# A change to a kernel

A Trainium2 kernel in Tile for eight cores. Each change is traced through the code before it is run; then its result is given, and at the end why.

## The inputs

From the reference program:

~~~python
D_MODEL = 1024
BATCH = 1
SEQ = 2048
DEPTH = 1
W_A = D_MODEL // 2
CONV_A_WIDTH = 31
DIFF_HEAD_DIM = 64
N_DIFF_HEADS = 4
W_B = N_DIFF_HEADS * 2 * DIFF_HEAD_DIM
W_C = D_MODEL // 2
CONV_C_WIDTH = 3
N_BRANCH = 3
Q_BLOCK = 128
NORM_EPS = 1e-6
SUBLN_EPS = 1e-5
SPLIT_SIZES = (W_A, W_A, W_A,
               W_B, W_B, W_B, W_B,
               W_C, W_C, W_C, W_C,
               N_BRANCH * D_MODEL)
N_IN = sum(SPLIT_SIZES)
SPLIT_IDX = tuple(int(i) for i in np.cumsum(SPLIT_SIZES)[:-1])
kernel_name = "hybrid_conformer_diffattn_shortconv_gated"
_drawn_inputs = setup_float32
def setup_float32(seed: int = 0) -> dict:
    key = jax.random.key(0)
    ks = jax.random.split(key, 20)
    f32 = jnp.float32
    nrm = lambda k, shape, scale: jax.random.normal(k, shape, f32) * scale
    return {
        "x": jax.random.normal(ks[0], (BATCH, SEQ, D_MODEL), f32),
        "norm_g": 1.0 + nrm(ks[1], (DEPTH, D_MODEL), 0.05),
        "w_in": nrm(ks[2], (DEPTH, D_MODEL, N_IN), D_MODEL ** -0.5),
        "gate_b": nrm(ks[3], (DEPTH, N_BRANCH * D_MODEL), 0.02),
        "conv_a_w": nrm(ks[4], (DEPTH, CONV_A_WIDTH, W_A), CONV_A_WIDTH ** -0.5),
        "conv_a_b": nrm(ks[5], (DEPTH, W_A), 0.02),
        "ln_a_g": 1.0 + nrm(ks[6], (DEPTH, W_A), 0.05),
        "ln_a_b": nrm(ks[7], (DEPTH, W_A), 0.02),
        "w_a_out": nrm(ks[8], (DEPTH, W_A, D_MODEL), W_A ** -0.5),
        "lam_q1": nrm(ks[9], (DEPTH, DIFF_HEAD_DIM), 0.1),
        "lam_k1": nrm(ks[10], (DEPTH, DIFF_HEAD_DIM), 0.1),
        "lam_q2": nrm(ks[11], (DEPTH, DIFF_HEAD_DIM), 0.1),
        "lam_k2": nrm(ks[12], (DEPTH, DIFF_HEAD_DIM), 0.1),
        "subln_g": 1.0 + nrm(ks[13], (DEPTH, 2 * DIFF_HEAD_DIM), 0.05),
        "w_b_out": nrm(ks[14], (DEPTH, W_B, D_MODEL), W_B ** -0.5),
        "conv_c_w": nrm(ks[15], (DEPTH, CONV_C_WIDTH, W_C), CONV_C_WIDTH ** -0.5),
        "w_c_out": nrm(ks[16], (DEPTH, W_C, D_MODEL), W_C ** -0.5),
        "w_o": nrm(ks[17], (DEPTH, D_MODEL, D_MODEL), D_MODEL ** -0.5),
        "final_g": 1.0 + nrm(ks[18], (D_MODEL,), 0.05),
    }
def setup_float32(seed=0):
    import zlib
    import numpy as np
    out = dict(_drawn_inputs(seed))
    spreads = {}
    factors = {'gate_b': 8.0,
     'conv_a_b': 8.0,
     'ln_a_g': 5.205,
     'ln_a_b': 24.757,
     'lam_q1': 30.025,
     'lam_k1': 44.299,
     'lam_k2': 34.584,
     'subln_g': 4.714,
     'lam_q2': 8.0}
    for name, (base, spread) in spreads.items():
        noise = np.random.default_rng([zlib.crc32(name.encode()), seed]).standard_normal(out[name].shape)
        drawn = base * np.exp(spread * noise) if base else spread * noise
        out[name] = __import__('jax').numpy.asarray(drawn.astype(out[name].dtype))
    for name, factor in factors.items():
        out[name] = (out[name] * factor).astype(out[name].dtype)
    return out
def setup_inputs():
    return {k: jnp.asarray(v).astype(jnp.bfloat16) for k, v in setup_float32(0).items()}
~~~

## The kernel

This version passes the check below. Parts that the changes do not touch are left out, as marked.

~~~python
from concourse import mybir
import concourse.bass as bass
from concourse.masks import make_identity
BF = mybir.dt.bfloat16
F32 = mybir.dt.float32
AX = mybir.AxisListType
AF = mybir.ActivationFunctionType
ALU = mybir.AluOpType
NEG = -1.0e30
G = [list(range(8))]
SHARD = ("core_a", "core_b", "hbm")
PE_ = mybir.EngineType.PE
ACT_ = mybir.EngineType.Activation
DVE_ = mybir.EngineType.DVE
DEPTH = 3
FILL = 42
def input_shard_spec():
    return {
        "x": (None, SHARD, None),
        "conv_a_w": (None, None, SHARD),
    }
def kernel(tc, ins, outs):
    nc = tc.nc
    with (
        tc.sbuf_pool(name="const", bufs=1) as cp,
        tc.sbuf_pool(name="wseg", bufs=7) as wp,
        tc.sbuf_pool(name="tmp", bufs=2) as tp,
        tc.sbuf_pool(name="tmpa", bufs=4) as ta,
        tc.sbuf_pool(name="pexp", bufs=4) as xp,
        tc.psum_pool(name="pmm", bufs=2) as pmm,
        tc.psum_pool(name="ps1", bufs=1) as ps1,
        tc.psum_pool(name="ps2", bufs=2) as ps2,
        tc.psum_pool(name="po", bufs=2) as pop,
        tc.sbuf_pool(name="shared", bufs=1) as sp,
        tc.sbuf_pool(name="evp", bufs=2) as ep,
    ):
        steps = body(tc, nc, ins, outs[0], cp, wp, tp, ta, xp, pmm, ps1, ps2, pop, sp, ep)
        with tc.manual_schedule(engines={PE_, DVE_, ACT_}):
            next(steps)
        with tc.manual_schedule(engines={PE_}):
            env = next(steps)
        with tc.manual_schedule(engines={PE_, DVE_, ACT_}):
            finish_t1(tc, env)
def body(tc, nc, ins, out, cp, wp, tp, ta, xp, pmm, ps1, ps2, pop, sp, ep):
    V, S, P, T = nc.vector, nc.scalar, nc.gpsimd, nc.tensor
    xt = cp.tile([128, 2, 1024], BF, name="xt")
    nc.sync.dma_start(out=xt[:, 0, :], in_=ins["x"][0, 0:128, :])
    ng = cp.tile([128, 8], BF, name="ng")
# ... lines 49 to 51 left out
    def after(i, j):
        tc.add_manual_dep(i.ins, j.ins.name, mybir.DependencyInfo(mybir.DependencyClass.Sync, mybir.DependencyReason.DATA), reason="order")
    def load(o, i):
        ld = nc.sync.dma_start(out=o, in_=i).ins
        depth = DEPTH if len(loads) >= 12 else 6
        if len(loads) >= depth:
            tc.add_manual_dep(ld, loads[-depth].name, mybir.DependencyInfo(mybir.DependencyClass.Sync, mybir.DependencyReason.DATA), reason="bounded prefetch")
        loads.append(ld)
    def load_seg(s, n=4):
        w = wp.tile([128, 8, 512], BF, name="wseg")
        src = ins["w_in"][0, :, s * 512:(s + 1) * 512].rearrange("(p k) c -> p k c", k=8)
        for h in range(0, 8, n):
            load(w[:, h:h + n], src[:, h:h + n])
        return w
    def load_out(n):
        w = wp.tile([128, 4, 1024], BF, name="wseg")
        pat = "(b p) d -> p b d" if n == "w_b_out" else "(p b) d -> p b d"
        src = ins[n][0].rearrange(pat, b=4)
        for h in range(2):
            load(w[:, 2 * h:2 * h + 2], src[:, 2 * h:2 * h + 2])
        return w
# ... lines 73 to 75 left out
    mhalf = cp.tile([128, 1], F32, name="mhalf")
    P.memset(mhalf[:], -0.5)
    half = cp.tile([128, 1], F32, name="half")
    P.memset(half[:], 0.5)
    warm = cp.tile([128, 1], F32, name="warm")
    S.activation(warm[:], mhalf[:], AF.Exp)
    ident = cp.tile([128, 128], BF, name="ident")
    P.memset(ident[:], 0.0)
    identd = P.affine_select(out=ident[:], in_=ident[:], compare_op=ALU.not_equal, fill=1.0, base=0, pattern=[[-1, 128]], channel_multiplier=1)
    QT = cp.tile([65, 2048], BF, name="QT")
    KT = cp.tile([65, 2048], BF, name="KT")
    QT2 = cp.tile([128, 2048], BF, name="QT2")
    KT2 = cp.tile([128, 2048], BF, name="KT2")
    VV = cp.tile([128, 16, 129], BF, name="VV")
    wt = cp.tile([128, 512], BF, name="wt")
# ... lines 91 to 93 left out
    rx = cp.tile([128, 4, 260], BF, name="rx")
    V.memset(rx[:, :, 0:4], 0.0)
    hr = cp.tile([128, 9, 8], BF, name="hr")
    V.memset(hr[:, 0:1, :], 0.0)
    mcols = []
    for j in range(4):
        mc = cp.tile([128, 65], BF, name=f"mcol{j}")
        V.memset(mc[:], 0.0)
        mcols.append(mc)
    def rsq(o, i, pr=slice(0, 128)):
        n = i.shape[1]
        return P.tensor_tensor(out=o[pr], in0=i[pr], in1=mhalf[pr].to_broadcast([pr.stop - pr.start, n]), op=ALU.pow)
    def keep_warm(n):
        wm = ps1.tile([128, 2, 512], F32, name="s1")
        for _ in range(n):
            T.matmul(wm[:, 0, :], ident[:], wt[:], start=True, stop=True)
    keep_warm(4)
    hT = cp.tile([128, 8, 256], BF, name="hT")
    hraw = sp.tile([128, 8, 256], BF, name="hraw", tag="shA")
    junk = sp.tile([128, 2, 1024], BF, name="junk", tag="shB")
    ss = cp.tile([128, 2], F32, name="ss")
    ng32 = cp.tile([128, 8], F32, name="ng32")
    V.tensor_copy(ng32[:], ng[:])
    id32 = cp.tile([128, 128], F32, name="id32")
    V.tensor_copy(id32[:], ident[:])
    pts = [pmm.tile([128, 4, 256], BF, name="mm") for _ in range(2)]
    for kh in range(2):
        for t in range(2):
            for k in range(4):
                T.transpose(pts[kh][:, k, t * 128:(t + 1) * 128], xt[:, t, kh * 4 + k:1024:8], ident[:])
    V.tensor_tensor(out=hraw[:, 0:4, :], in0=pts[0][:], in1=ng[:, 0:4].unsqueeze(2).to_broadcast([128, 4, 256]), op=ALU.mult)
    for k in range(4):
        S.activation(hraw[:, 4 + k, :], pts[1][:, k, :], AF.Copy, scale=ng32[:, 4 + k:5 + k])
    V.scalar_tensor_tensor(out=junk[:, 0, :], in0=xt[:, 0, :], scalar=1.0, in1=xt[:, 0, :], op0=ALU.mult, op1=ALU.mult, accum_out=ss[:, 0:1])
    S.activation(junk[:, 1, :], xt[:, 1, :], AF.Square, accum_out=ss[:, 1:2])
    rs = cp.tile([128, 2], F32, name="rs")
    V.tensor_scalar(out=rs[:], in0=ss[:], scalar1=1.0 / 1024, scalar2=1e-6, op0=ALU.mult, op1=ALU.add)
    rsq(rs, rs)
    rsb = []
    for t in range(2):
        rb = tp.tile([128, 128], F32, name="rb")
        P.tensor_copy(rb[:], rs[:, t:t + 1].to_broadcast([128, 128]))
        rsb.append(rb)
    pair = cp.tile([128, 2, 64], F32, name="pair")
    for n in range(2):
        P.tensor_tensor(out=pair[:, n, :], in0=id32[:, 0:64], in1=id32[:, 64:128], op=ALU.add)
    twoid = cp.tile([128, 128], BF, name="twoid")
    P.tensor_tensor(out=twoid[:], in0=ident[:], in1=ident[:], op=ALU.add)
    def proj(ps, w, cols, rhs=None):
        for k in range(8):
            T.matmul(ps, w[:, k, cols], hT[:, k, :] if rhs is None else hT[:, k, rhs], start=(k == 0), stop=(k == 7))
    def blk(b):
        return slice(b, 512, 4)
    qs = sp.tile([128, 4, 256], BF, name="qs", tag="shC")
    ks = sp.tile([128, 4, 256], BF, name="ks", tag="shD")
    vs = sp.tile([128, 2, 8, 128], BF, name="vs", tag="shB")
    rsp = ps1.tile([128, 2, 512], F32, name="s1")
    rsf = cp.tile([128, 256], F32, name="rsf")
    for s, dst in ((3, qs), (4, ks)):
        if s == 3:
            pss = [ps2.tile([128, 2, 256], F32, name="s2", tag="s2") for _ in range(2)]
        else:
            pss = [pmm.tile([128, 2, 256], F32, name="mm") for _ in range(2)]
        kss = ((0, 1), (2, 3), (4, 5, 6, 7)) if s == 3 else ((0, 1, 2, 3), (4, 5, 6, 7))
        for kk in kss:
            for b in range(4):
                if s == 4 and kk[0] == 0 and b == 1:
                    for t in range(2):
                        T.matmul(rsp[:, 0, t * 128:(t + 1) * 128], rsb[t][:], id32[:], start=True, stop=True)
                    S.copy(rsf[:], rsp[:, 0, 0:256])
                    for b2 in range(2):
# ... lines 165 to 173 left out
        V.tensor_tensor(out=hT[:, 4:8, :], in0=hraw[:, 4:8, :], in1=rsf[:].unsqueeze(1).to_broadcast([128, 4, 256]), op=ALU.mult)
    for t in range(2):
        ps = ps2.tile([128, 512], F32, name="s2", tag="s2")
# ... lines 177 to 180 left out
    with tc.collective(replica_groups=G, shared_outs=[QT[0:64, :], KT[0:64, :], QT2[64:128, :], KT2[64:128, :], VV[:, :, 0:128]], sems=5) as cc:
        i0 = cc.remote_dma_broadcast_einops(QT[0:64, :].rearrange("p (r t) -> p r t", r=8), qs[:], remote_sem=cc.sems[0], rearrange="R (S c) b t -> S (b c) R t", sizes={"c": 16})
# ... lines 183 to 185 left out
        i2 = cc.remote_dma_broadcast_einops(VV[:, :, 0:128], vs[:].rearrange("p t s e -> p t (s e)"), remote_sem=cc.sems[2], rearrange="R p t (S e) -> S p (R t) e")
        cc.wait_inc(cc.sems[0], i0, acquire=[QT[0:64, :]])
        cc.wait_inc(cc.sems[1], i1, acquire=[KT[0:64, :]])
        cc.wait_inc(cc.sems[3], i3, acquire=[QT2[64:128, :]])
        cc.wait_inc(cc.sems[4], i4, acquire=[KT2[64:128, :]])
        cc.wait_inc(cc.sems[2], i2, acquire=[VV[:, :, 0:128]])
    par = cp.tile([128, 48], F32, name="par")
    hgb = cp.tile([128, 24], F32, name="hgb")
    maskq = cp.tile([128, 128], BF, name="maskq")
    P.memset(maskq[:], 0.0)
    P.affine_select(out=maskq[:], in_=maskq[:], compare_op=ALU.is_ge, fill=NEG, base=0, pattern=[[-1, 128]], channel_multiplier=1)
    maskk = cp.tile([128, 128], BF, name="maskk")
    P.memset(maskk[:], 0.0)
    P.affine_select(out=maskk[:], in_=maskk[:], compare_op=ALU.is_ge, fill=NEG, base=0, pattern=[[1, 128]], channel_multiplier=-1)
    onesm = cp.tile([128, 128], BF, name="onesm")
    V.memset(onesm[:], 1.0 / 512.0)
    negid = cp.tile([128, 128], BF, name="negid")
    V.tensor_scalar(out=negid[:], in0=ident[:], scalar1=-1.0, scalar2=None, op0=ALU.mult)
# ... lines 204 to 206 left out
    par16 = cp.tile([128, 48], BF, name="par16")
    lamv = cp.tile([128, 4, 64], BF, name="lamv")
    sg = cp.tile([128, 128], BF, name="sg")
    fg = cp.tile([128, 1024], BF, name="fg")
    nc.sync.dma_start(out=par16[:, 24:28], in_=ins["conv_a_b"].rearrange("o (p b) -> p (o b)", b=4))
    nc.sync.dma_start(out=par16[:, 28:32], in_=ins["ln_a_g"].rearrange("o (p b) -> p (o b)", b=4))
    nc.sync.dma_start(out=par16[:, 32:36], in_=ins["ln_a_b"].rearrange("o (p b) -> p (o b)", b=4))
    nc.sync.dma_start(out=par16[:, 36:48].rearrange("p (k b) -> p k b", b=4), in_=ins["conv_c_w"][0].rearrange("k (p b) -> p k b", b=4))
    nc.sync.dma_start(out=par16[:, 0:24].rearrange("p (i b) -> p i b", b=4), in_=ins["gate_b"][0].rearrange("(i p b) -> p i b", b=4, p=128))
    for j, n in enumerate(("lam_q1", "lam_k1", "lam_q2", "lam_k2")):
        nc.sync.dma_start(out=lamv[:, j, :], in_=ins[n][0, :].partition_broadcast(128))
    nc.sync.dma_start(out=sg[:], in_=ins["subln_g"][0, :].partition_broadcast(128))
    pidv = nc.vector.partition_id()
    CB, LG, LB, CW = 24, 28, 32, 36
    u = sp.tile([128, 4, 8, 32], BF, name="u", tag="shE")
    for b2 in range(2):
        pss = [pmm.tile([128, 2, 256], F32, name="mm") for _ in range(2)]
# ... lines 224 to 226 left out
        for b in range(2):
            ps = pss[b]
            tg = ta.tile([128, 256], F32, name="tga", tag="tA")
            S.activation(tg[:], ps[:, 0, :], AF.Tanh, scale=0.5)
            last_u = V.scalar_tensor_tensor(out=u[:, b2 * 2 + b].rearrange("p j g -> p g j"), in0=tg[:].rearrange("p (g j) -> p g j", j=8), scalar=1.0, in1=ps[:, 1, :].rearrange("p (g j) -> p g j", j=8), op0=ALU.add, op1=ALU.mult)
    with tc.collective(replica_groups=G, shared_outs=[rx[:, b, 4:260] for b in range(4)], sems=4) as cc:
        for b in range(4):
            i0 = cc.remote_dma_broadcast_einops(rx[:, b, 4:260].rearrange("p (r g) -> p r g", r=8), u[:, b], remote_sem=cc.sems[b], rearrange="R (S c) j g -> S (j c) R g", sizes={"c": 16})
        for b in range(4):
            cc.wait_inc(cc.sems[b], i0, acquire=[rx[:, b, 4:260]])
    after(V.tensor_copy(par[:], par16[:]), last_u)
    V.tensor_scalar(out=hgb[:], in0=par[:, 0:24], scalar1=0.5, scalar2=None, op0=ALU.mult)
    Wq = cp.tile([128, 40, 4], BF, name="Wq")
    P.memset(Wq[:], 0.0)
    E16 = cp.tile([128, 16], BF, name="E16")
    with nc.allow_low_precision("sum of a 0/1 row with a single 1"):
        V.tensor_reduce(out=E16[:], in_=ident[:].rearrange("p (j c) -> p c j", c=16), axis=AX.X, op=ALU.add)
    V.tensor_scalar(out=E16[:], in0=E16[:], scalar1=0.5, scalar2=None, op0=ALU.mult)
    Tm = cp.tile([128, 4, 5, 8, 16], BF, name="Tm")
    pc = cp.tile([128, 4, 258], BF, name="pc")
    actc = cp.tile([128, 4, 256], BF, name="actc")
    hs = cp.tile([128, 4, 2], BF, name="hs")
    segs[2] = load_seg(2)
    for j in range(8):
        q0 = max(0, 9 - j)
        k0 = q0 + j - 9
        n = min(40 - q0, 31 - k0)
        nc.sync.dma_start(out=Wq[j * 16:(j + 1) * 16, q0:q0 + n, :], in_=ins["conv_a_w"][0, k0:k0 + n, :].rearrange("k (c b) -> c k b", b=4))
    for b in range(4):
        P.tensor_tensor(out=Tm[:, b].rearrange("p m j c -> p j m c"), in0=E16[:].unsqueeze(1).unsqueeze(1).to_broadcast([128, 8, 5, 16]), in1=Wq[:].rearrange("p (m j) b -> p j m b", j=8)[:, ::-1, :, b].unsqueeze(3).to_broadcast([128, 8, 5, 16]), op=ALU.mult)
    for s in (11, 12, 7, 10):
        segs[s] = load_seg(s)
    fg2 = cp.tile([128, 512], BF, name="fg2")
    x2 = cp.tile([128, 2, 512], BF, name="x2")
    fgh = cp.tile([128, 512], BF, name="fgh")
    def load_late():
        nc.sync.dma_start(out=fg[:], in_=ins["final_g"][:].partition_broadcast(128))
        for n in range(2):
            nc.sync.dma_start(out=fg2[n * 64:(n + 1) * 64, :], in_=ins["final_g"][n * 512:(n + 1) * 512].partition_broadcast(64))
            nc.sync.dma_start(out=x2[n * 64:(n + 1) * 64], in_=ins["x"][0, 128:256, n * 512:(n + 1) * 512].rearrange("(g p) c -> p g c", g=2))
    scz = cp.tile([128, 4, 256], BF, name="scz")
    saz = cp.tile([128, 4, 8, 32], BF, name="saz")
    tgt = cp.tile([128, 24, 256], BF, name="tgt")
    ysend = cp.tile([128, 4, 8, 32], BF, name="ysend")
    yr = cp.tile([128, 4, 8, 32], BF, name="yr")
    yb = sp.tile([128, 4, 256], BF, name="yb", tag="shC")
    ycen = cp.tile([128, 4, 256], BF, name="ycen")
    ysq = sp.tile([128, 4, 256], BF, name="ysq", tag="shD")
    vln = cp.tile([128, 2], F32, name="vln")
    za = sp.tile([128, 4, 256], BF, name="za", tag="shE")
    tza = sp.tile([128, 4, 256], F32, name="tza", tag="shB")
    acta = cp.tile([128, 4, 256], BF, name="acta")
    mac = cp.tile([128, 8, 256], BF, name="mac")
    sg4 = cp.tile([128, 128], F32, name="sg4")
    gz = cp.tile([128, 2, 512], BF, name="gz")
    actbT = cp.tile([128, 4, 256], BF, name="actbT")
    mT = sp.tile([128, 8, 256], BF, name="mT", tag="shA")
    osend = [cp.tile([128, 8, 128], BF, name=f"osend{t}") for t in range(2)]
    orec = [cp.tile([128, 8, 128], BF, name=f"orec{t}") for t in range(2)]
    nlam = cp.tile([128, 1], F32, name="nlam")
    tail = []
    def mm():
        if tail:
            tail.append(1)
            if len(tail) % 2:
                return ps2.tile([128, 512], F32, name="s2", tag="s2")
        return pmm.tile([128, 512], F32, name="mm", tag="mm")
    def gates(w, s):
        for b2 in range(2):
            ps = pmm.tile([128, 2, 256], F32, name="mm")
            for b in range(2):
                proj(ps[:, b, :], w, blk(b2 * 2 + b))
                if b == 0:
                    yield
            for b in range(2):
                d = s * 4 + b2 * 2 + b
                S.activation(tgt[:, d, :], ps[:, b, :], AF.Tanh, bias=hgb[:, d:d + 1], scale=0.5)
            yield
    def gates_t(w, s, t):
        tok = slice(t * 128, (t + 1) * 128)
        ps = mm()
        for b in range(4):
            proj(ps[:, b * 128:(b + 1) * 128], w, blk(b), tok)
            if b == 1:
                yield
        for b in range(4):
            d = s * 4 + b
            S.activation(tgt[:, d, tok], ps[:, b * 128:(b + 1) * 128], AF.Tanh, bias=hgb[:, d:d + 1], scale=0.5)
        yield
    def out_proj(n, act, g0):
        w = load_out(n)
        for d2 in range(4):
            ps = pmm.tile([128, 2, 256], F32, name="mm")
# ... lines 320 to 328 left out
    def b_z(t):
        ps = mm()
        for k in range(8):
            T.matmul(ps[:], hT[:, k, t * 128:(t + 1) * 128], segs[6][:, k, :], start=(k == 0), stop=(k == 7))
            if k == 3:
                yield
        tb = ta.tile([128, 512], F32, name="tb", tag="tA")
        S.activation(tb[:], ps[:], AF.Tanh, scale=0.5)
        V.scalar_tensor_tensor(out=tb[:], in0=tb[:], scalar=1.0, in1=ps[:], op0=ALU.add, op1=ALU.mult)
        P.tensor_tensor(out=gz[:, t, :].rearrange("p (h e) -> p h e", h=4), in0=tb[:].rearrange("p (h e) -> p h e", h=4), in1=sg4[:].unsqueeze(1).to_broadcast([128, 4, 128]), op=ALU.mult)
        yield
    def a_out(t):
        w = segs["wa"]
        av_ = acta[:].rearrange("p b (j g) -> p b j g", g=32)[:, :, :, t * 16:(t + 1) * 16]
        for hf in range(2):
            ps = mm()
            for b in range(4):
                for k in range(4):
                    T.matmul(ps[:, b * 128:(b + 1) * 128].rearrange("p (j g) -> p j g", g=16), w[:, k, hf * 512 + b:hf * 512 + 512:4], av_[:, k], start=(k == 0), stop=(k == 3))
            mt = ta.tile([128, 4, 128], BF, name="mt", tag="tA")
            for b in range(4):
                V.scalar_tensor_tensor(out=mt[:, b].rearrange("p (g j) -> p j g", j=8), in0=tgt[:, hf * 4 + b, t * 128:(t + 1) * 128].rearrange("p (g j) -> p j g", j=8), scalar=1.0, in1=ps[:, b * 128:(b + 1) * 128].rearrange("p (j g) -> p j g", g=16), op0=ALU.add, op1=ALU.mult)
            md = mac[:, hf * 4:hf * 4 + 4, t * 128:(t + 1) * 128]
            if t == 1:
                yield
            V.tensor_tensor(out=md, in0=md, in1=mt[:], op=ALU.add)
            yield
    def b_out(wb, t0, n):
        tok = slice(t0, t0 + n)
        for hf in range(2):
            ps = mm()
            for b in range(4):
                for k in range(4):
                    T.matmul(ps[:, b * n:(b + 1) * n], wb[:, k, hf * 512 + b:hf * 512 + 512:4], actbT[:, k, tok], start=(k == 0), stop=(k == 3))
            mt = ta.tile([128, 4, n], BF, name="mt", tag="tA")
            V.scalar_tensor_tensor(out=mt[:], in0=tgt[:, 8 + hf * 4:12 + hf * 4, tok], scalar=1.0, in1=ps[:, 0:4 * n].rearrange("p (b t) -> p b t", b=4), op0=ALU.add, op1=ALU.mult)
            V.tensor_tensor(out=mT[:, hf * 4:hf * 4 + 4, tok], in0=mac[:, hf * 4:hf * 4 + 4, tok], in1=mt[:], op=ALU.add)
            yield
    pows = []
    def b_chain(t):
        ov = orec[t][:].rearrange("p (h m) e -> p h m e", m=2)
        av = ta.tile([128, 4, 128], F32, name="av", tag="tA")
        V.scalar_tensor_tensor(out=av[:], in0=ov[:, :, 1, :], scalar=nlam[:], in1=ov[:, :, 0, :], op0=ALU.mult, op1=ALU.add)
        sq = ta.tile([128, 4, 128], F32, name="sq", tag="tA")
        V.tensor_scalar(out=sq[:], in0=av[:], scalar1=2.0 ** 65, scalar2=-(2.0 ** 65), op0=ALU.min, op1=ALU.max)
        S.activation(sq[:], sq[:], AF.Square, scale=2.0 ** -40)
        P.tensor_tensor(out=av[:], in0=av[:], in1=gz[:, t, :].rearrange("p (h e) -> p h e", h=4), op=ALU.mult)
        yield
        sr = tp.tile([128, 4], F32, name="sr")
        V.tensor_reduce(out=sr[:], in_=sq[:], axis=AX.X, op=ALU.add)
        sv = tp.tile([128, 4], F32, name="sv")
        V.tensor_scalar(out=sv[:], in0=sr[:], scalar1=1.0 / 128, scalar2=1e-5 * 2.0 ** -80, op0=ALU.mult, op1=ALU.add)
        pows.append(rsq(sv, sv))
        fin_ok = tp.tile([128, 4], F32, name="finok")
        V.tensor_scalar(out=fin_ok[:], in0=sr[:], scalar1=2.0 ** 48, scalar2=2.0 ** -40, op0=ALU.is_lt, op1=ALU.mult)
        yield
        V.tensor_tensor(out=sv[:], in0=sv[:], in1=fin_ok[:], op=ALU.mult)
        ab = tp.tile([128, 4, 128], BF, name="ab")
        for h in range(4):
            if h % 2:
                S.activation(ab[:, h, :], av[:, h, :], AF.Copy, scale=sv[:, h:h + 1])
            else:
                V.tensor_scalar(out=ab[:, h, :], in0=av[:, h, :], scalar1=sv[:, h:h + 1], scalar2=None, op0=ALU.mult)
        return ab
    def b_transpose(ab, t0):
        pt = pmm.tile([128, 1024], BF, name="mm", tag="mm") if t0 == 0 else pop.tile([128, 512], BF, name="o")
        for h in range(4):
            T.transpose(pt[:, h * 128:(h + 1) * 128], ab[:, h, :], ident[:])
        (S.copy if t0 == 0 else V.tensor_copy)(actbT[:, :, t0:t0 + 128], pt[:, 0:512].rearrange("p (h t) -> p h t", h=4))
    def w_o(wo, t):
        tok = slice(t * 128, (t + 1) * 128)
        y = cp.tile([128, 1024], F32, name="y")
        fs = tp.tile([128, 2], F32, name="fs")
        fin = cp.tile([128, 1024], BF, name=f"fin{t}")
        pss = [mm(), mm()]
        for kh in (0, 4):
            for n in range(2):
                for k in range(kh, kh + 4):
                    T.matmul(pss[n][:], mT[:, k, tok], wo[n][:, k // 4, k % 4, :], start=(k == 0), stop=(k == 7))
                if kh == 4:
                    yn = y[:, n * 512:(n + 1) * 512]
                    V.scalar_tensor_tensor(out=yn, in0=pss[n][:], scalar=0.5, in1=xt[:, t, n * 512:(n + 1) * 512], op0=ALU.mult, op1=ALU.add)
                    S.activation(fin[:, n * 512:(n + 1) * 512], yn, AF.Square, accum_out=fs[:, n:n + 1])
                    if n == 0:
                        P.tensor_tensor(out=yn, in0=yn, in1=fg[:, 0:512], op=ALU.mult)
                yield
        fr = tp.tile([128, 1], F32, name="fr")
        V.tensor_tensor(out=fr[:], in0=fs[:, 0:1], in1=fs[:, 1:2], op=ALU.add)
        V.tensor_scalar(out=fr[:], in0=fr[:], scalar1=1.0 / 1024, scalar2=1e-6, op0=ALU.mult, op1=ALU.add)
        rsq(fr, fr)
        V.tensor_scalar(out=fin[:, 0:512], in0=y[:, 0:512], scalar1=fr[:], scalar2=None, op0=ALU.mult)
        V.scalar_tensor_tensor(out=fin[:, 512:1024], in0=y[:, 512:1024], scalar=fr[:], in1=fg[:, 512:1024], op0=ALU.mult, op1=ALU.mult)
        fin0.append(fin)
    fin0 = []
    def send0():
        evs = [ep.tile([128, 8, 512], BF, name="ev") for n in range(2)]
        with tc.collective(replica_groups=G, shared_outs=[orec[1][:]] + [e[:] for e in evs], sems=3) as cc:
            i1 = cc.remote_dma_broadcast_einops(orec[1][:], osend[1][:], remote_sem=cc.sems[2], rearrange="R p S e -> S p R e")
            for n in range(2):
                i0 = cc.remote_dma_broadcast_einops(evs[n][:], fin0[0][:, n * 512:(n + 1) * 512], remote_sem=cc.sems[n], repeat="R p f -> S p R f")
            cc.wait_inc(cc.sems[2], i1, acquire=[orec[1][:]])
            yield
            for n in range(2):
                cc.wait_inc(cc.sems[n], i0, acquire=[evs[n][:]])
        for n in range(2):
            nc.sync.dma_start(out=out[0].rearrange("(r t p) d -> p r t d", t=2, p=128)[:, :, 0, n * 512:(n + 1) * 512], in_=evs[n][:])
    fin1 = []
    def w_o64(wo, g):
        tok = slice(128 + 64 * g, 192 + 64 * g)
        ps = mm()
        T.matmul(ps[:], twoid[:], x2[:, g, :], start=True, stop=False, skip_group_check=True)
        yield
        for k in range(8):
            for n in range(2):
                T.matmul(ps[n * 64:(n + 1) * 64, :], mT[:, k, tok], wo[n][:, k // 4, k % 4, :], start=False, stop=(k == 7), skip_group_check=True)
            if k == 3:
                yield
        fs = tp.tile([128, 1], F32, name="fs2")
        fin = cp.tile([128, 512], BF, name=f"fin2{g}")
        yg = ta.tile([128, 512], F32, name="yg", tag="tA")
        S.activation(fin[:], ps[:], AF.Square, scale=0.5, accum_out=fs[:])
        yield
        pq = ps1.tile([128, 2, 512], F32, name="s1")
        prf = pair[:].rearrange("p n t -> p (n t)")
        T.matmul(pq[:, 0, 0:1], prf, fs[:], start=True, stop=True)
        fr = tp.tile([128, 1], F32, name="fr")
        V.tensor_scalar(out=fr[:], in0=pq[:, 0, 0:1], scalar1=1.0 / 1024, scalar2=1e-6, op0=ALU.mult, op1=ALU.add)
        rsq(fr, fr)
        V.tensor_tensor(out=yg[:], in0=ps[:], in1=fgh[:], op=ALU.mult)
        yield
        V.tensor_scalar(out=fin[:], in0=yg[:], scalar1=fr[:], scalar2=None, op0=ALU.mult)
        fin1.append(fin)
    def send1():
        evs = [wp.tile([128, 8, 512], BF, name="wseg") for _ in range(2)]
        with tc.collective(replica_groups=G, shared_outs=[e[:] for e in evs], sems=2) as cc:
            tc.add_manual_dep(cc.barrier_signals[0], pows[1].ins.name, mybir.DependencyInfo(mybir.DependencyClass.Sync, mybir.DependencyReason.DATA), reason="order")
            for g in range(2):
                i0 = cc.remote_dma_broadcast_einops(evs[g][:], fin1[g][:], remote_sem=cc.sems[g], repeat="R p f -> S p R f")
            for g in range(2):
                cc.wait_inc(cc.sems[g], i0, acquire=[evs[g][:]])
        for g in range(2):
            for n in range(2):
                nc.sync.dma_start(out=out[0].rearrange("(r t p) d -> p r t d", t=4, p=64)[:, :, 2 + g, n * 512:(n + 1) * 512], in_=evs[g][n * 64:(n + 1) * 64])
    def filler():
        ccs = []
        for b2 in range(2):
            ps = pmm.tile([128, 2, 256], F32, name="mm")
# ... lines 476 to 479 left out
            cc_ = ta.tile([128, 2, 256], F32, name="ccs", tag="tA")
            S.copy(cc_[:], ps[:])
            ccs.append(cc_)
            yield
        for b2 in range(2):
            ps = pmm.tile([128, 2, 256], F32, name="mm")
# ... lines 486 to 491 left out
        P.tensor_copy(hs[:], pc[:, :, 256:258])
        with tc.collective(replica_groups=G, shared_outs=[hr[:, 1:9, :]], sems=1) as cc:
            i0 = cc.remote_dma_broadcast_einops(hr[:, 1:9, :], hs[:].rearrange("p b t -> p (b t)"), remote_sem=cc.sems[0], repeat="R p f -> S p R f")
            cc.wait_inc(cc.sems[0], i0, acquire=[hr[:, 1:9, :]])
        for b2 in range(2):
            ps = pmm.tile([128, 2, 256], F32, name="mm")
# ... lines 498 to 501 left out
            tz2 = ta.tile([128, 2, 256], F32, name="tz2", tag="tA")
# ... lines 503 to 508 left out
        for b2 in range(2):
            ps = pmm.tile([128, 2, 256], F32, name="mm")
# ... lines 511 to 516 left out
        with tc.collective(replica_groups=G, shared_outs=[yr[:, b] for b in range(4)], sems=4) as cc:
            for b in range(4):
                i0 = cc.remote_dma_broadcast_einops(yr[:, b], ysend[:, b], remote_sem=cc.sems[b], rearrange="R (j c) S g -> S (R c) j g", sizes={"c": 16})
            for b in range(4):
                cc.wait_inc(cc.sems[b], i0, acquire=[yr[:, b]])
        w4 = load_seg(15)
        yield from gates(w1, 1)
        w5 = load_seg(16)
        V.tensor_copy(pc[:, :, 0:2], hr[:, bass.ds(pidv, 1), :].rearrange("p o (b t) -> p (o b) t", t=2))
        for b in range(4):
            cv = ta.tile([128, 256], F32, name="cv", tag="tA")
# ... lines 528 to 530 left out
            ps = pmm.tile([128, 2, 256], F32, name="mm")
# ... lines 532 to 534 left out
            tz = ta.tile([128, 256], F32, name="tz", tag="tA")
# ... lines 536 to 543 left out
        it = gates(w4, 4)
        yield next(it)
        pst = pmm.tile([128, 512], F32, name="mm")
        for b in range(4):
            T.matmul(pst[:, 0:256], onesm[:], yb[:, b, :], start=(b == 0), stop=(b == 3))
        V.tensor_tensor(out=ycen[:], in0=yb[:], in1=pst[:, 0:256].unsqueeze(1).to_broadcast([128, 4, 256]), op=ALU.subtract)
        S.activation(ysq[:], ycen[:], AF.Square)
        yield from it
        pvr = pmm.tile([128, 512], F32, name="mm")
# ... lines 553 to 555 left out
        V.tensor_scalar(out=vln[:], in0=pvr[:, 0:2], scalar1=1e-6, scalar2=None, op0=ALU.add)
        rsq(vln, vln)
        rbs = []
        for t in range(2):
            rb = tp.tile([128, 128], F32, name="rb")
            P.tensor_copy(rb[:], vln[:, t:t + 1].to_broadcast([128, 128]))
            rbs.append(rb)
        it = gates(w5, 5)
        yield next(it)
        yield next(it)
        prl = pmm.tile([128, 512], F32, name="mm")
        for t in range(2):
            T.matmul(prl[:, t * 128:(t + 1) * 128], rbs[t][:], id32[:], start=True, stop=True)
        V.tensor_tensor(out=ycen[:], in0=ycen[:], in1=prl[:, 0:256].unsqueeze(1).to_broadcast([128, 4, 256]), op=ALU.mult)
# ... lines 570 to 572 left out
        V.scalar_tensor_tensor(out=tza[:], in0=tza[:], scalar=1.0, in1=za[:], op0=ALU.add, op1=ALU.mult)
# ... lines 574 to 576 left out
        lp = cp.tile([128, 2, 64], F32, name="lp")
        lpi = V.tensor_tensor(out=lp[:], in0=lamv[:, 0:4:2, :], in1=lamv[:, 1:4:2, :], op=ALU.mult)
        ls = cp.tile([128, 2], F32, name="ls")
        after(lpi, last_a)
        V.tensor_reduce(out=ls[:], in_=lp[:], axis=AX.X, op=ALU.add)
        le = cp.tile([128, 2], F32, name="le")
        S.activation(le[:], ls[:], AF.Exp)
        V.tensor_tensor(out=nlam[:], in0=le[:, 1:2], in1=le[:, 0:1], op=ALU.subtract)
        V.tensor_scalar(out=nlam[:], in0=nlam[:], scalar1=-0.2, scalar2=None, op0=ALU.add)
        after(V.tensor_scalar(out=sg4[:], in0=sg[:], scalar1=0.4, scalar2=None, op0=ALU.mult), last_a)
        segs[6] = load_seg(6)
        yield from b_z(0)
        wa = load_out("w_a_out")
        segs["wa"] = wa
        yield from a_out(0)
        segs[13], segs[14] = load_seg(13), load_seg(14)
        segs["wb"] = load_out("w_b_out")
        for n in range(2):
            w = wp.tile([128, 2, 4, 512], BF, name="wseg")
            for hf in range(2):
                load(w[:, hf], ins["w_o"][0, hf * 512:(hf + 1) * 512, n * 512:(n + 1) * 512].rearrange("(p b) c -> p b c", b=4))
            wo.append(w)
        load_late()
        ch0 = b_chain(0)
        next(ch0)
        next(ch0)
        ab0 = last(ch0)
        yield from gates_t(segs[13], 2, 0)
        yield from gates_t(segs[14], 3, 0)
        b_transpose(ab0, 0)
        P.tensor_tensor(out=fgh[:], in0=fg2[:], in1=half[:].to_broadcast([128, 512]), op=ALU.mult)
        yield
        yield
        yield from b_out(segs["wb"], 0, 128)
        yield from w_o(wo, 0)
    def last(g):
        try:
            while True:
                next(g)
        except StopIteration as e:
            return e.value
    wo = []
    fl = filler()
    steps = [0, 0]
    def fill_even():
        steps[0] += 1
        while steps[1] * 50 < steps[0] * FILL:
            next(fl, None)
            steps[1] += 1
    def fill(n=1):
        for _ in range(n):
            next(fl, None)
    chunks = [[0, 2, 4, 6], [8, 10, 12, 14], [1, 3, 5, 7], [9, 11, 13, 15]]
    def pass1(c):
        for j, i in enumerate(chunks[c]):
            ng_ = (i + 8) // 8
            mx = tp.tile([128, 2], F32, name="mx")
            for g in range(ng_):
                t = min(8, i + 1 - 8 * g)
                kb0 = 8 * g
                s1 = ps1.tile([128, 2, 512], F32, name="s1")
# ... lines 638 to 657 left out
        pm = ps2.tile([128, 512], F32, name="s2", tag="s2") if c == 0 else pmm.tile([128, 512], F32, name="mm")
# ... lines 659 to 664 left out
    for _ in p1s[0]:
        fill(2)
    for _ in range(4):
# ... lines 668 to 670 left out
    for c in range(4):
        tiles = chunks[c]
        oa = pop.tile([128, 2, 129], F32, name="o")
        ob = pop.tile([128, 2, 129], F32, name="o")
        ot = [oa[:, 0, :], oa[:, 1, :], ob[:, 0, :], ob[:, 1, :]]
        QV = QT[:].rearrange("p (i t) -> p i t", t=128)
        nkb = tiles[3] + 1
        prev = None
        def pv(pe, kb, j0):
            for j in range(j0, 4):
                T.matmul(ot[j], pe[:, j * 128:(j + 1) * 128], VV[:, kb, :], start=(kb == 0 and j % 2 == 0), stop=(kb == tiles[j]), skip_group_check=True)
        done1 = 0
        for kb in range(nkb):
            j0 = sum(1 for i in tiles if i < kb)
            s2 = ps2.tile([128, 4, 128], F32, name="s2", tag="s2")
# ... lines 686 to 689 left out
            pe = xp.tile([128, 512], BF, name="pe")
# ... lines 691 to 704 left out
        for x, ox in enumerate((oa, ob)):
            rl = tp.tile([128, 2], F32, name="rl")
# ... lines 707 to 709 left out
            if x == 0:
                for z in range(2):
                    S.activation(od[:, z, :], ox[:, z, 0:128], AF.Copy, scale=rl[:, z:z + 1])
            else:
                V.tensor_tensor(out=od, in0=ox[:, :, 0:128], in1=rl[:].unsqueeze(2).to_broadcast([128, 2, 128]), op=ALU.mult)
        if c == 1:
            t = 0
            with tc.collective(replica_groups=G, shared_outs=[orec[t][:]], sems=1) as cc:
                i0 = cc.remote_dma_broadcast_einops(orec[t][:], osend[t][:], remote_sem=cc.sems[0], rearrange="R p S e -> S p R e")
                cc.wait_inc(cc.sems[0], i0, acquire=[orec[t][:]])
    for _ in fl:
        pass
    sd = send0()
    next(sd)
    tail.append(1)
    yield dict(locals())
def finish_t1(tc, e):
    b_z, a_out, gates_t, b_chain, b_out, w_o, segs, keep_warm = (e[n] for n in ("b_z", "a_out", "gates_t", "b_chain", "b_out", "w_o", "segs", "keep_warm"))
    run = lambda g: [None for _ in g]
    run(b_z(1))
    ch = b_chain(1)
    ao = a_out(1)
    g13 = gates_t(segs[13], 2, 1)
    g14 = gates_t(segs[14], 3, 1)
    next(ch)
    next(ao)
    next(ch)
    run(e["sd"])
    next(ao)
    next(ao)
    ab1 = e["last"](ch)
    next(ao)
    run(g13)
    run(g14)
    wb_, wc = e["w_o64"](e["wo"], 0), e["w_o64"](e["wo"], 1)
    keep_warm(1)
    e["b_transpose"](ab1, 128)
    next(wb_)
    next(wc)
    run(b_out(segs["wb"], 128, 64))
    bc = b_out(segs["wb"], 192, 64)
    next(bc)
    next(wb_)
    next(wb_)
    next(bc)
    next(wb_)
    next(wc)
    run(wb_)
    run(wc)
    e["send1"]()
~~~

## The check

Each version is built for the chip and then run in the instruction-level simulator with its race detector on. The run must end, and the outputs must be finite and agree with the reference within bounds. A version can fail by a data race, a semaphore race, a deadlock, NaN or inf, wrong values, a read of memory that it has not written, or a refusal by the build. The simulator fills memory that was never written with NaN and refuses most reads of bytes that still belong to an earlier tile. Tile gives a tile its slot at its first write; tiles of one tag take their slots in the order in which the code first writes them, while other ready work may be reordered; a deadlock over slots is found when the kernel is built.

## Change 1, to the kernel above

~~~diff
--- before.py
+++ after.py
@@ -13,7 +13,7 @@
 ACT_ = mybir.EngineType.Activation
 DVE_ = mybir.EngineType.DVE
 DEPTH = 3
-FILL = 42
+FILL = 44
 def input_shard_spec():
     return {
         "x": (None, SHARD, None),
@@ -121,7 +121,8 @@
         for t in range(2):
             for k in range(4):
                 T.transpose(pts[kh][:, k, t * 128:(t + 1) * 128], xt[:, t, kh * 4 + k:1024:8], ident[:])
-    V.tensor_tensor(out=hraw[:, 0:4, :], in0=pts[0][:], in1=ng[:, 0:4].unsqueeze(2).to_broadcast([128, 4, 256]), op=ALU.mult)
+    for k in (0, 2):
+        V.tensor_tensor(out=hraw[:, k:k + 2, :], in0=pts[0][:, k:k + 2, :], in1=ng[:, k:k + 2].unsqueeze(2).to_broadcast([128, 2, 256]), op=ALU.mult)
     for k in range(4):
         S.activation(hraw[:, 4 + k, :], pts[1][:, k, :], AF.Copy, scale=ng32[:, 4 + k:5 + k])
     V.scalar_tensor_tensor(out=junk[:, 0, :], in0=xt[:, 0, :], scalar=1.0, in1=xt[:, 0, :], op0=ALU.mult, op1=ALU.mult, accum_out=ss[:, 0:1])
@@ -134,9 +135,11 @@
         rb = tp.tile([128, 128], F32, name="rb")
         P.tensor_copy(rb[:], rs[:, t:t + 1].to_broadcast([128, 128]))
         rsb.append(rb)
-    pair = cp.tile([128, 2, 64], F32, name="pair")
-    for n in range(2):
-        P.tensor_tensor(out=pair[:, n, :], in0=id32[:, 0:64], in1=id32[:, 64:128], op=ALU.add)
+    quad = cp.tile([128, 4, 32], F32, name="quad")
+    q64 = tp.tile([128, 64], F32, name="q64")
+    P.tensor_tensor(out=q64[:], in0=id32[:, 0:64], in1=id32[:, 64:128], op=ALU.add)
+    P.tensor_tensor(out=q64[:, 0:32], in0=q64[:, 0:32], in1=q64[:, 32:64], op=ALU.add)
+    P.tensor_scalar(out=quad[:], in0=q64[:, 0:32].unsqueeze(1).to_broadcast([128, 4, 32]), scalar1=1.0 / 1024, scalar2=None, op0=ALU.mult)
     twoid = cp.tile([128, 128], BF, name="twoid")
     P.tensor_tensor(out=twoid[:], in0=ident[:], in1=ident[:], op=ALU.add)
     def proj(ps, w, cols, rhs=None):
@@ -234,8 +237,8 @@
             i0 = cc.remote_dma_broadcast_einops(rx[:, b, 4:260].rearrange("p (r g) -> p r g", r=8), u[:, b], remote_sem=cc.sems[b], rearrange="R (S c) j g -> S (j c) R g", sizes={"c": 16})
         for b in range(4):
             cc.wait_inc(cc.sems[b], i0, acquire=[rx[:, b, 4:260]])
-    after(V.tensor_copy(par[:], par16[:]), last_u)
-    V.tensor_scalar(out=hgb[:], in0=par[:, 0:24], scalar1=0.5, scalar2=None, op0=ALU.mult)
+    P.tensor_copy(par[:], par16[:])
+    P.tensor_tensor(out=hgb[:], in0=par[:, 0:24], in1=half[:].to_broadcast([128, 24]), op=ALU.mult)
     Wq = cp.tile([128, 40, 4], BF, name="Wq")
     P.memset(Wq[:], 0.0)
     E16 = cp.tile([128, 16], BF, name="E16")
@@ -256,14 +259,14 @@
         P.tensor_tensor(out=Tm[:, b].rearrange("p m j c -> p j m c"), in0=E16[:].unsqueeze(1).unsqueeze(1).to_broadcast([128, 8, 5, 16]), in1=Wq[:].rearrange("p (m j) b -> p j m b", j=8)[:, ::-1, :, b].unsqueeze(3).to_broadcast([128, 8, 5, 16]), op=ALU.mult)
     for s in (11, 12, 7, 10):
         segs[s] = load_seg(s)
-    fg2 = cp.tile([128, 512], BF, name="fg2")
-    x2 = cp.tile([128, 2, 512], BF, name="x2")
-    fgh = cp.tile([128, 512], BF, name="fgh")
+    fg2 = cp.tile([128, 256], BF, name="fg2")
+    x2 = cp.tile([128, 4, 256], BF, name="x2")
+    fgh = cp.tile([128, 256], BF, name="fgh")
     def load_late():
         nc.sync.dma_start(out=fg[:], in_=ins["final_g"][:].partition_broadcast(128))
-        for n in range(2):
-            nc.sync.dma_start(out=fg2[n * 64:(n + 1) * 64, :], in_=ins["final_g"][n * 512:(n + 1) * 512].partition_broadcast(64))
-            nc.sync.dma_start(out=x2[n * 64:(n + 1) * 64], in_=ins["x"][0, 128:256, n * 512:(n + 1) * 512].rearrange("(g p) c -> p g c", g=2))
+        for n in range(4):
+            nc.sync.dma_start(out=fg2[n * 32:(n + 1) * 32, :], in_=ins["final_g"][n * 256:(n + 1) * 256].partition_broadcast(32))
+            nc.sync.dma_start(out=x2[n * 32:(n + 1) * 32], in_=ins["x"][0, 128:256, n * 256:(n + 1) * 256].rearrange("(g p) c -> p g c", g=4))
     scz = cp.tile([128, 4, 256], BF, name="scz")
     saz = cp.tile([128, 4, 8, 32], BF, name="saz")
     tgt = cp.tile([128, 24, 256], BF, name="tgt")
@@ -356,7 +359,7 @@
     def b_out(wb, t0, n):
         tok = slice(t0, t0 + n)
         for hf in range(2):
-            ps = mm()
+            ps = pmm.tile([128, 512], F32, name="mm")
             for b in range(4):
                 for k in range(4):
                     T.matmul(ps[:, b * n:(b + 1) * n], wb[:, k, hf * 512 + b:hf * 512 + 512:4], actbT[:, k, tok], start=(k == 0), stop=(k == 3))
@@ -371,24 +374,24 @@
         V.scalar_tensor_tensor(out=av[:], in0=ov[:, :, 1, :], scalar=nlam[:], in1=ov[:, :, 0, :], op0=ALU.mult, op1=ALU.add)
         sq = ta.tile([128, 4, 128], F32, name="sq", tag="tA")
         V.tensor_scalar(out=sq[:], in0=av[:], scalar1=2.0 ** 65, scalar2=-(2.0 ** 65), op0=ALU.min, op1=ALU.max)
-        S.activation(sq[:], sq[:], AF.Square, scale=2.0 ** -40)
         P.tensor_tensor(out=av[:], in0=av[:], in1=gz[:, t, :].rearrange("p (h e) -> p h e", h=4), op=ALU.mult)
-        yield
         sr = tp.tile([128, 4], F32, name="sr")
-        V.tensor_reduce(out=sr[:], in_=sq[:], axis=AX.X, op=ALU.add)
+        for h in range(4):
+            if h < 2:
+                S.activation(sq[:, h, :], sq[:, h, :], AF.Square, scale=2.0 ** -40, accum_out=sr[:, h:h + 1])
+            else:
+                V.scalar_tensor_tensor(out=sq[:, h, :], in0=sq[:, h, :], scalar=2.0 ** -80, in1=sq[:, h, :], op0=ALU.mult, op1=ALU.mult, accum_out=sr[:, h:h + 1])
+        yield
         sv = tp.tile([128, 4], F32, name="sv")
         V.tensor_scalar(out=sv[:], in0=sr[:], scalar1=1.0 / 128, scalar2=1e-5 * 2.0 ** -80, op0=ALU.mult, op1=ALU.add)
-        pows.append(rsq(sv, sv))
+        rsq(sv, sv)
         fin_ok = tp.tile([128, 4], F32, name="finok")
         V.tensor_scalar(out=fin_ok[:], in0=sr[:], scalar1=2.0 ** 48, scalar2=2.0 ** -40, op0=ALU.is_lt, op1=ALU.mult)
         yield
-        V.tensor_tensor(out=sv[:], in0=sv[:], in1=fin_ok[:], op=ALU.mult)
         ab = tp.tile([128, 4, 128], BF, name="ab")
         for h in range(4):
-            if h % 2:
-                S.activation(ab[:, h, :], av[:, h, :], AF.Copy, scale=sv[:, h:h + 1])
-            else:
-                V.tensor_scalar(out=ab[:, h, :], in0=av[:, h, :], scalar1=sv[:, h:h + 1], scalar2=None, op0=ALU.mult)
+            i = (P if h == 3 else V).tensor_scalar(out=ab[:, h, :], in0=av[:, h, :], scalar1=sv[:, h:h + 1], scalar2=fin_ok[:, h:h + 1], op0=ALU.mult, op1=ALU.mult)
+        pows.append(i)
         return ab
     def b_transpose(ab, t0):
         pt = pmm.tile([128, 1024], BF, name="mm", tag="mm") if t0 == 0 else pop.tile([128, 512], BF, name="o")
@@ -433,42 +436,44 @@
         for n in range(2):
             nc.sync.dma_start(out=out[0].rearrange("(r t p) d -> p r t d", t=2, p=128)[:, :, 0, n * 512:(n + 1) * 512], in_=evs[n][:])
     fin1 = []
-    def w_o64(wo, g):
-        tok = slice(128 + 64 * g, 192 + 64 * g)
-        ps = mm()
-        T.matmul(ps[:], twoid[:], x2[:, g, :], start=True, stop=False, skip_group_check=True)
+    def w_o32(wo, g):
+        tok = slice(128 + 32 * g, 160 + 32 * g)
+        ps = ps2.tile([128, 512], F32, name="s2", tag="s2") if g < 2 else pop.tile([128, 512], F32, name="o")
+        T.matmul(ps[:, 0:256], twoid[:], x2[:, g, :], start=True, stop=False, skip_group_check=True)
         yield
         for k in range(8):
-            for n in range(2):
-                T.matmul(ps[n * 64:(n + 1) * 64, :], mT[:, k, tok], wo[n][:, k // 4, k % 4, :], start=False, stop=(k == 7), skip_group_check=True)
+            for n in range(4):
+                T.matmul(ps[n * 32:(n + 1) * 32, 0:256], mT[:, k, tok], wo[n // 2][:, k // 4, k % 4, (n % 2) * 256:(n % 2) * 256 + 256], start=False, stop=(k == 7), skip_group_check=True)
             if k == 3:
                 yield
         fs = tp.tile([128, 1], F32, name="fs2")
-        fin = cp.tile([128, 512], BF, name=f"fin2{g}")
-        yg = ta.tile([128, 512], F32, name="yg", tag="tA")
-        S.activation(fin[:], ps[:], AF.Square, scale=0.5, accum_out=fs[:])
+        fin = cp.tile([128, 256], BF, name=f"fin2{g}")
+        yg = ta.tile([128, 256], F32, name="yg", tag="tA")
+        S.activation(fin[:], ps[:, 0:256], AF.Square, scale=0.5, accum_out=fs[:])
         yield
         pq = ps1.tile([128, 2, 512], F32, name="s1")
-        prf = pair[:].rearrange("p n t -> p (n t)")
-        T.matmul(pq[:, 0, 0:1], prf, fs[:], start=True, stop=True)
+        qf = quad[:].rearrange("p n t -> p (n t)")
+        T.matmul(pq[:, 0, 0:1], qf, fs[:], start=True, stop=True)
         fr = tp.tile([128, 1], F32, name="fr")
-        V.tensor_scalar(out=fr[:], in0=pq[:, 0, 0:1], scalar1=1.0 / 1024, scalar2=1e-6, op0=ALU.mult, op1=ALU.add)
+        V.tensor_scalar(out=fr[:], in0=pq[:, 0, 0:1], scalar1=1e-6, scalar2=None, op0=ALU.add)
         rsq(fr, fr)
-        V.tensor_tensor(out=yg[:], in0=ps[:], in1=fgh[:], op=ALU.mult)
-        yield
+        V.tensor_tensor(out=yg[:], in0=ps[:, 0:256], in1=fgh[:], op=ALU.mult)
         V.tensor_scalar(out=fin[:], in0=yg[:], scalar1=fr[:], scalar2=None, op0=ALU.mult)
         fin1.append(fin)
     def send1():
-        evs = [wp.tile([128, 8, 512], BF, name="wseg") for _ in range(2)]
-        with tc.collective(replica_groups=G, shared_outs=[e[:] for e in evs], sems=2) as cc:
+        evs = []
+        for _ in range(2):
+            ev = wp.tile([128, 2, 8, 256], BF, name="wseg")
+            evs += [ev[:, 0], ev[:, 1]]
+        with tc.collective(replica_groups=G, shared_outs=evs, sems=4) as cc:
             tc.add_manual_dep(cc.barrier_signals[0], pows[1].ins.name, mybir.DependencyInfo(mybir.DependencyClass.Sync, mybir.DependencyReason.DATA), reason="order")
-            for g in range(2):
-                i0 = cc.remote_dma_broadcast_einops(evs[g][:], fin1[g][:], remote_sem=cc.sems[g], repeat="R p f -> S p R f")
-            for g in range(2):
-                cc.wait_inc(cc.sems[g], i0, acquire=[evs[g][:]])
-        for g in range(2):
-            for n in range(2):
-                nc.sync.dma_start(out=out[0].rearrange("(r t p) d -> p r t d", t=4, p=64)[:, :, 2 + g, n * 512:(n + 1) * 512], in_=evs[g][n * 64:(n + 1) * 64])
+            for g in range(4):
+                i0 = cc.remote_dma_broadcast_einops(evs[g], fin1[g][:], remote_sem=cc.sems[g], repeat="R p f -> S p R f")
+            for g in range(4):
+                cc.wait_inc(cc.sems[g], i0, acquire=[evs[g]])
+        for g in range(4):
+            for n in range(4):
+                nc.sync.dma_start(out=out[0].rearrange("(r t p) d -> p r t d", t=8, p=32)[:, :, 4 + g, n * 256:(n + 1) * 256], in_=evs[g][n * 32:(n + 1) * 32])
     def filler():
         ccs = []
         for b2 in range(2):
@@ -604,11 +609,12 @@
         yield from gates_t(segs[13], 2, 0)
         yield from gates_t(segs[14], 3, 0)
         b_transpose(ab0, 0)
-        P.tensor_tensor(out=fgh[:], in0=fg2[:], in1=half[:].to_broadcast([128, 512]), op=ALU.mult)
+        P.tensor_tensor(out=fgh[:], in0=fg2[:], in1=half[:].to_broadcast([128, 256]), op=ALU.mult)
         yield
         yield
         yield from b_out(segs["wb"], 0, 128)
         yield from w_o(wo, 0)
+        yield from b_z(1)
     def last(g):
         try:
             while True:
@@ -726,7 +732,6 @@
 def finish_t1(tc, e):
     b_z, a_out, gates_t, b_chain, b_out, w_o, segs, keep_warm = (e[n] for n in ("b_z", "a_out", "gates_t", "b_chain", "b_out", "w_o", "segs", "keep_warm"))
     run = lambda g: [None for _ in g]
-    run(b_z(1))
     ch = b_chain(1)
     ao = a_out(1)
     g13 = gates_t(segs[13], 2, 1)
@@ -741,19 +746,27 @@
     next(ao)
     run(g13)
     run(g14)
-    wb_, wc = e["w_o64"](e["wo"], 0), e["w_o64"](e["wo"], 1)
+    wq = [e["w_o32"](e["wo"], g) for g in range(4)]
     keep_warm(1)
     e["b_transpose"](ab1, 128)
-    next(wb_)
-    next(wc)
+    next(wq[0])
+    next(wq[1])
     run(b_out(segs["wb"], 128, 64))
     bc = b_out(segs["wb"], 192, 64)
     next(bc)
-    next(wb_)
-    next(wb_)
+    next(wq[0])
+    next(wq[0])
+    next(wq[1])
+    next(wq[1])
     next(bc)
-    next(wb_)
-    next(wc)
-    run(wb_)
-    run(wc)
+    run(wq[0])
+    next(wq[2])
+    run(wq[1])
+    next(wq[2])
+    next(wq[3])
+    next(wq[2])
+    next(wq[3])
+    next(wq[3])
+    run(wq[2])
+    run(wq[3])
     e["send1"]()
~~~

### Trace

**Step 1. The hunks, in order.**
- `FILL` goes from 42 to 44, so filler steps are taken sooner.
- The `hraw[:, 0:4]` multiply splits into two DVE instructions that read bank `pts[0]`.
- `pair` becomes `quad` [128,4,32], with scratch `q64` in pool `tmp`.
- `par` and `hgb` move from DVE to Pool, and one `after(...)` goes.
- `fg2`, `x2`, `fgh` and their loads are cut in four column blocks of 256.
- `b_out` takes tag `mm` only.
- `b_chain` accumulates `sr` per head on ACT and DVE. `ab` uses two pointer scalars, head 3 on Pool, and `pows` changes its instruction.
- `w_o64` becomes `w_o32`, with PSUM tags `s2` and `o`.
- `send1` has four quarters, two `wseg` tiles and four semaphores.
- `b_z(1)` moves into the filler, and `finish_t1` is reordered.

**Step 2. FILL.** Could `b_chain(0)` be emitted before the `c == 1` collective that writes `orec[0]`? The calls to `fill_even` are left out. Counting filler yields back from the end gives `b_z(1)` 2, `w_o` 4, `b_out` 2, bare 2 and `gates_t` 2+2, so `b_chain(0)` lies 14 steps before the end. It was 12 from the end before, and the ratio rises by 2 in 50 while the filler grows by 2. Chunks have `nkb` of 7, 15, 8 and 16, so the collective comes at trip 22 of 46. The printed lines do not show `b_chain(0)` moved across it. The exact count stays with the unseen lines.

**Step 3. hraw.** k=0 writes columns 0:2 and k=2 writes 2:4, so all four are covered. One PSUM input is used per instruction, with `ng` in SBUF, which is legal on DVE.

**Step 4. quad.** `q64[p,j]` is 1 where p%64==j. Adding columns 32:64 into 0:32 leaves 1 where p%32==j, in place and element for element. Each Q7 core reads only its own partitions here, so the Trainium skill's GPSIMD warning about partitions written by another core does not bite. `quad` then holds 1/1024, exact in fp32. As lhsT, column n*32+t sums `fs` over p%32==t, which is one token's four blocks. The later `scalar1=1e-6` add replaces the former scale and add, so the mean is counted once.

**Step 5. par and hgb on Pool.** Both are SBUF, and `half` was memset to 0.5. Are the `par16` bytes present? The same DMAs fill 0:24, 24:28, 28:32, 32:36 and 36:48, which is all 48, and the data dependency remains. The removed `after` ordered the DVE copy behind `last_u`; no byte of `par` is touched by `last_u`. Those small DMAs wait for no result of `par`, so Pool waiting on them closes no cycle.

**Step 6. Quarter loads.** Block n occupies partitions 32n to 32n+31 and columns 256n onward. `x2` source row g*32+p lands at [32n+p, g]. Four trips fill all partitions of `fg2` and `x2`. `load_late()` precedes the `fgh` multiply in the filler.

**Step 7. b_chain.** Does `sr` have all its columns? h=0,1 come from the ACT `accum_out` and h=2,3 from the DVE one, both fp32. ACT gives (2^-40·a)^2; DVE gives (a·2^-80)·a, the same scale. With a clamped at 2^65 the intermediates are 2^-15 and 2^50, both finite. For tiny a the loss lies far below eps·2^-80. `ab` becomes `(av*sv)*fin_ok`; the clamp bounds `sr` by about 2^57, and `fin_ok` still zeroes overflow rows. An infinite `av` would have met zero in the old product as well. Both pointer scalars have the same dtype, as the Trainium skill requires of two in one VectorE instruction; here it is fp32. Head 3 on Pool touches only SBUF. Two yields remain, matching two `next` calls and `last`.

**Step 8. pows.** Each chain appends its h=3 Pool instruction, so `pows[1]` is chain 1's. It is emitted by `e["last"](ch)` before `send1`, and needs nothing from that collective.

**Step 9. b_z(1).** `segs[6]` and `sg4` are set before `b_z(0)`, so both exist. `w_o`'s tail after its last yield runs before `b_z(1)` starts, so `fin0` is filled before `send0`. `gz[:,1]` is written ahead of `b_chain(1)` in program order. `tail` is empty then, so `mm()` returns tag `mm`; `w_o`'s two tiles are released by its DVE and ACT reads.

**Step 10. PSUM slots in the finish.** `tail` has length 1, so `mm()` gives `mm`, `s2`, `mm`, `s2` to a_out hf0, a_out hf1, g13 and g14. wq0 and wq1 then take the two `s2` slots, whose readers were emitted earlier. `b_out` no longer competes for `s2`. For tag `o`, `b_transpose` takes one slot, wq2 the other, and wq3 the transpose's slot, freed by its copy to `actbT`. `s1` has one slot: keep_warm, then pq0 to pq3, each read by DVE before the next in program order. No wait points forward.

**Step 11. w_o32.** `start=True` on the `twoid` matmul covers 128 partitions and 256 columns. The PSUM page of the Trainium skill says it clears the bank's bits in the written quadrants and sets those columns. Later 32-row matmuls start at partitions 0, 32, 64 and 96 with `start=False`, so each adds to 2x. n=0,1 use `wo[0]` columns 0:256 and 256:512; n=2,3 use `wo[1]` likewise. Do groups read finished `mT`? Groups 0 and 1 read 128:192, after `run(b_out(...,128,64))`. Groups 2 and 3 read 192:256, after the second `next(bc)`.

**Step 12. Small buffers.** `fs2` has two slots. wq2's ACT write needs wq0's pq matmul, emitted by `run(wq[0])`; wq3's needs wq1's, emitted before too. `fr` and `yg` follow DVE order. `av`, `sq` and two `mt` tiles fit tag `tA`'s four slots. Three nexts plus `run` match three yields, and `fin1` fills in order 0,1,2,3.

**Step 13. send1.** A `[128,2,8,256]` bf16 tile is 8192 bytes per partition, as before, and two are used. Each half receives [128,8,256] under its own semaphore. Output row r*256+(4+g)*32+p covers 128 to 255 of each core's rows, disjoint from `send0`'s.

**Step 14. Forecast.** No fault follows from the printed lines. The riskiest new access is the partition-sliced accumulation, closed by the full-height `T.matmul(ps[:, 0:256], twoid[:], ... start=True ...)`. The residual doubt is the unseen filler count and the builder's treatment of the Pool instruction with two pointer scalars. The version is expected to pass.

Verdict before the run: it passes the check (chance of passing: 83 in 100).

### Result

The version passed the check.

## Why change 1 passed

A near version was refused by the build:

~~~text
ValueError: I-2189 (InstTensorTensor): ins[0], tensor 's1_2185', is in PSUM, which the Pool engine (nc.gpsimd) cannot read or write, and the compiler refuses it. Issue this instruction on nc.vector or nc.scalar, or give it a tensor in SBUF
~~~

From that version to this one:

~~~diff
--- before.py
+++ after.py
@@ -137,6 +137,4 @@
         rsb.append(rb)
     quad = cp.tile([128, 4, 32], F32, name="quad")
-    epsv = cp.tile([128, 1], F32, name="epsv")
-    P.memset(epsv[:], 1e-6 * 256)
     q64 = tp.tile([128, 64], F32, name="q64")
     P.tensor_tensor(out=q64[:], in0=id32[:, 0:64], in1=id32[:, 64:128], op=ALU.add)
@@ -456,8 +454,8 @@
         pq = ps1.tile([128, 2, 512], F32, name="s1")
         qf = quad[:].rearrange("p n t -> p (n t)")
-        T.matmul(pq[:, 0, 0:1], qf, epsv[:], start=True, stop=False)
-        T.matmul(pq[:, 0, 0:1], qf, fs[:], start=False, stop=True)
+        T.matmul(pq[:, 0, 0:1], qf, fs[:], start=True, stop=True)
         fr = tp.tile([128, 1], F32, name="fr")
-        rsq(fr, pq[:, 0, 0:1])
+        V.tensor_scalar(out=fr[:], in0=pq[:, 0, 0:1], scalar1=1e-6, scalar2=None, op0=ALU.add)
+        rsq(fr, fr)
         V.tensor_tensor(out=yg[:], in0=ps[:, 0:256], in1=fgh[:], op=ALU.mult)
         V.tensor_scalar(out=fin[:], in0=yg[:], scalar1=fr[:], scalar2=None, op0=ALU.mult)
~~~

The break lay nearest in `w_o32`, between the `pq` matmul and the Pool power. `rsq` is `P.tensor_tensor(... in0=i[pr] ...)`, a Pool instruction, and `pq` is a PSUM tile from `ps1`. The line that keeps this right is `V.tensor_scalar(out=fr[:], in0=pq[:, 0, 0:1], scalar1=1e-6, scalar2=None, op0=ALU.add)`: DVE reads the PSUM column and writes `fr` in SBUF, and `rsq(fr, fr)` gives Pool only SBUF operands.

The near version called `rsq(fr, pq[:, 0, 0:1])`. The build refused I-2189 (InstTensorTensor), whose `ins[0]` is the tensor 's1_2185'; the name `s1` is that of the `pq` tile. The deciding rule, that Pool cannot access PSUM, is in the message and on the Trainium skill's PSUM page, and the two agree.

The removed `epsv` matmul was only another way to add the epsilon: four partitions times 256e-6, divided by 1024, is 1e-6, the same constant that DVE now adds. Its arithmetic was not what the build refused. The kernel before the change kept the same order, with a DVE `tensor_scalar` on `pq` ahead of `rsq(fr, fr)`.

On a chip. No chip run of this version is shown, and a pass in the simulator leaves that open.

The trace in hindsight. The forecast was right. One detail of step 9 is false: the two PSUM tiles of `w_o` are released by its DVE reads alone, since the ACT Square reads `yn`, a slice of the SBUF tile `y`. The slot argument there still holds, because the DVE reads come before `b_z(1)`. Step 10 comes closest to the deciding point with pq0 to pq3 "each read by DVE", and step 4 names the `scalar1=1e-6` add. Neither states that Pool may not read `pq`, and step 14 names the partition-sliced accumulation as the riskiest access instead. Step 7 checks Pool's memory only for head 3 of `ab`. Step 2's placement of `b_chain(0)` rests on left-out lines and says so. The pass settles, for build and simulator, both doubts of step 14: the filler count and the Pool instruction with two pointer scalars.

To carry over. When an epsilon add or a scale between a matmul and a Pool power is folded away, check which engine then reads the PSUM tile: Pool needs its operand in SBUF, so a VectorE or ScalarE instruction must read PSUM first.
